# A change to a kernel

A Trainium2 kernel in raw Bass. Each change is traced through the code before it is run; then its result is given, and at the end why.

## The inputs

From the reference program:

~~~python
D_MODEL = 2048
BATCH = 1
SEQ = 512
DEPTH = 1
SGU_WIDTH = D_MODEL
SGU_GROUPS = 8
SGU_GROUP_DIM = SGU_WIDTH // SGU_GROUPS
SGU_CHUNK = 128
GLA_HEADS = 4
GLA_KEY_WIDTH = D_MODEL // 2
GLA_VALUE_WIDTH = D_MODEL
GLA_HEAD_K = GLA_KEY_WIDTH // GLA_HEADS
GLA_HEAD_V = GLA_VALUE_WIDTH // GLA_HEADS
GLA_GATE_RANK = 16
GLA_GATE_TEMP = 16.0
GLA_CHUNK = 64
PEER_HEADS = 8
PEER_N_KEYS = 128
PEER_N_EXPERTS = PEER_N_KEYS * PEER_N_KEYS
PEER_QUERY_DIM = 256
PEER_HALF = PEER_QUERY_DIM // 2
PEER_TOPK = 16
PEER_TOKEN_BLOCK = 64
EPS = 1e-6
IN_SPLIT_SIZES = (SGU_WIDTH, SGU_WIDTH,
                  GLA_KEY_WIDTH, GLA_KEY_WIDTH,
                  GLA_VALUE_WIDTH, GLA_VALUE_WIDTH,
                  GLA_GATE_RANK,
                  D_MODEL, D_MODEL)
IN_WIDTH = sum(IN_SPLIT_SIZES)
kernel_name = "hybrid_sgu_gla_peer_block"
_drawn_inputs = setup_inputs
def setup_inputs(seed: int = 0) -> dict:
    key = jax.random.key(seed)
    ks = jax.random.split(key, 20)
    f32 = jnp.float32
    L, D = DEPTH, D_MODEL
    def nrm(k, shape, scale):
        return jax.random.normal(k, shape, f32) * scale
    return {
        "x": jax.random.normal(ks[0], (BATCH, SEQ, D), f32),
        "g_mix": 1.0 + nrm(ks[1], (L, D), 0.02),
        "w_in": nrm(ks[2], (L, D, IN_WIDTH), D ** -0.5),
        "w_s": nrm(ks[3], (L, SGU_GROUPS, SGU_CHUNK, SGU_CHUNK), SGU_CHUNK ** -0.5),
        "b_s": 1.0 + nrm(ks[4], (L, SGU_GROUPS, SGU_CHUNK), 0.02),
        "ln_v_g": 1.0 + nrm(ks[5], (L, SGU_WIDTH), 0.02),
        "ln_v_b": nrm(ks[6], (L, SGU_WIDTH), 0.02),
        "w_alpha_up": nrm(ks[7], (L, GLA_GATE_RANK, GLA_KEY_WIDTH), GLA_GATE_RANK ** -0.5),
        "b_alpha": nrm(ks[8], (L, GLA_KEY_WIDTH), 0.02),
        "gla_norm_g": 1.0 + nrm(ks[9], (L, GLA_HEAD_V), 0.02),
        "w_branch_a": nrm(ks[10], (L, SGU_WIDTH, D), SGU_WIDTH ** -0.5),
        "w_branch_b": nrm(ks[11], (L, GLA_VALUE_WIDTH, D), GLA_VALUE_WIDTH ** -0.5),
        "w_out": nrm(ks[12], (L, D, D), D ** -0.5),
        "g_ffn": 1.0 + nrm(ks[13], (L, D), 0.02),
        "w_query": nrm(ks[14], (L, D, PEER_HEADS * PEER_QUERY_DIM), D ** -0.5),
        "sub_keys": nrm(ks[15], (L, PEER_HEADS, 2, PEER_N_KEYS, PEER_HALF), PEER_HALF ** -0.5),
        "expert_u": nrm(ks[16], (L, PEER_N_EXPERTS, D), D ** -0.5),
        "expert_v": nrm(ks[17], (L, PEER_N_EXPERTS, D), D ** -0.5),
        "g_final": 1.0 + nrm(ks[18], (D,), 0.02),
    }
def setup_inputs(seed=0):
    import zlib
    import numpy as np
    out = dict(_drawn_inputs(seed))
    spreads = {}
    factors = {'g_mix': 3.481,
     'b_s': 8.0,
     'ln_v_g': 8.0,
     'ln_v_b': 8.0,
     'b_alpha': 8.0,
     'gla_norm_g': 8.0,
     'g_ffn': 8.0,
     'w_query': 6.018,
     'sub_keys': 6.024,
     'expert_u': 6.629,
     'expert_v': 5.993,
     'g_final': 2.841}
    for name, (base, spread) in spreads.items():
        noise = np.random.default_rng([zlib.crc32(name.encode()), seed]).standard_normal(out[name].shape)
        drawn = base * np.exp(spread * noise) if base else spread * noise
        out[name] = __import__('jax').numpy.asarray(drawn.astype(out[name].dtype))
    for name, factor in factors.items():
        out[name] = (out[name] * factor).astype(out[name].dtype)
    return out
~~~

## The kernel

This version passes the check below. Parts that the changes do not touch are left out, as marked.

~~~python
from contextlib import ExitStack, contextmanager
import concourse.bass as bass
from concourse import mybir
F32 = mybir.dt.float32
F32R = mybir.dt.float32r
U32 = mybir.dt.uint32
BF16 = mybir.dt.bfloat16
ALU = mybir.AluOpType
ACT = mybir.ActivationFunctionType
AX_X = mybir.AxisListType.X
P = 128
T = 512
D = 2048
TT = T // P
KT = D // P
BW = 512
NB = D // BW
HEADS = 4
DK, DV = 256, 512
DT = DK // P
CHUNK = 64
NCH = T // CHUNK
GROUPS = 8
RANK = 16
STACK = 80
PH = 8
KEYS = 128
TOPK = 16
ETILES = 128
EG = 4
EPS = 1e-6
GATE_TEMP = 16.0
LOWEST = -3.4e38
WTOK = 4
STAGE_TOK = 32
DENSE_T = 3
DENSE = DENSE_T * P
SLOTS = PH * TOPK
ROW_BUFS = 4
VALUE_BUFS = 8
EXTRA = 32
# ... lines 42 to 48 stand in the diff
TRAIL = ETILES - FIRST_STEP - STEPS * STAGES
PIECES = 4
N_CONST = 7
EXTRA_SLOTS = P // EXTRA
EXTRA_ROWS = SLOTS // EXTRA_SLOTS
LATE = 16
U_ROWS = SLOTS - LATE + EXTRA_ROWS
V_ROWS = LATE + EXTRA_ROWS + SLOTS
WEIGHTED_UNIT = 12
EXTRA_GAP = 2
FIRST_UNIT = 1 + KT + 2 * KT + KT + HEADS * (2 * 2 + 4 + 4) + 4 * KT
N_UNITS = 1 + KT + 2 * KT + KT + HEADS * (2 * 2 + 4 + 4) + 4 * KT + ETILES + ETILES
class Count:
    def __init__(self, start=0):
        self.base, self.k, self.total = start, 0, 0
    def next(self, by=1):
        self.k += by
        self.total += by
        return self.base + self.k
    def now(self, off=0):
        return self.base + (self.k + off)
def positions():
    unit, acc, evac, found = 0, 0, [1] * 4, {}
    for name, units, accs, reads in (
            ("v", KT, 3 * NB, (NB,) * 4), ("gates", 2 * KT, 0, (KT, KT, 0, 0)),
            ("spatial", KT, 0, (KT // 2, KT // 2, 0, 0)),
            ("alow", 1, 0, (0, 0, 1, 0)), ("attention", 12 * HEADS, 6 * HEADS, (3 * HEADS,) * 4),
            ("merge_spatial", KT, 0, (KT // 2, KT // 2, 0, 0)),
            ("merge_attention", KT, 0, (KT // 2, KT // 2, 0, 0)),
            ("residual", KT, 3 * NB, (NB,) * 4), ("query", KT, 0, (KT // 2, KT // 2, 0, 0)),
            ("experts", ETILES, 0, (ETILES // 2, ETILES // 2, 0, 0)),
            ("values", ETILES, (NB - 1) * ETILES, (ETILES,) * 4), ("end", 0, 0, (0,) * 4)):
        found[name] = {"unit": unit, "acc": acc, "evac": list(evac)}
        unit, acc, evac = unit + units, acc + accs, [e + r for e, r in zip(evac, reads)]
    assert unit == N_UNITS
    return found
AT = positions()
@contextmanager
def repeat(eng, n, *counts):
    with eng.Fori(0, n) as i:
        starts = [(c.base, c.k, c.total) for c, _ in counts]
        for c, per in counts:
            c.base, c.k = i * per + (c.base + c.k), 0
        yield i
        for (c, per), (_, _, total) in zip(counts, starts):
            assert c.total - total == per, (c.total - total, per)
    for (c, per), (base, k, total) in zip(counts, starts):
        c.base, c.k, c.total = base + (k + n * per), 0, total + n * per
RING_FROM = FIRST_UNIT + FIRST_STEP
def raw_place(unit):
    if unit < RING_FROM:
        return unit % 2
    turn = (unit - RING_FROM) % 3
    return (RING_FROM + turn) % 2 if turn < 2 else (2 if unit < AT["values"]["unit"] else 3)
def dots_by(unit):
    return min(U_ROWS, max(0, unit - FIRST_STEP) * U_ROWS // (ETILES - FIRST_STEP - 4))
def row_order():
    order, slots, extras = [], 0, 0
    for n in range(U_ROWS):
        if extras < EXTRA_ROWS and slots == 8 + EXTRA_GAP * extras:
            order.append((True, extras))
            extras += 1
        else:
            order.append((False, slots))
            slots += 1
# ... lines 114 to 120 stand in the diff
    return min(V_ROWS, early + max(0, unit - begin) * (V_ROWS - LATE) // (ETILES - 10 - begin))
assert sums_by(WEIGHTED_UNIT + 1) <= LATE + EXTRA_ROWS
def program(nc, x, x_t, weights, g_mix, g_ffn, g_final, w_s_t, b_s, ln_g, ln_b, w_up, b_alpha, norm_g,
            keys_t, g_ffn_row, expert_u, expert_v, out):
    with ExitStack() as ctx:
        place = [nc.sbuf_base + 511 & ~511]
        def at(name, shape, dtype, offset):
            return nc.alloc_sbuf_tensor_at(name, shape, dtype, offset=offset)
        def room(kilobytes):
            start = place[0]
            place[0] += int(kilobytes * 1024)
            return start
        region_x = room(64)
        x_high = at("x_high", [P, TT, KT, P], F32R, region_x)
        x_low = at("x_low", [P, TT, KT, P], F32R, region_x + 32 * 1024)
        raw = at("raw", [P, 2, D], F32, room(16))
        high = at("high", [P, 2, D], F32R, room(16))
        low = at("low", [P, 2, D], F32R, room(16))
        region_a = room(32)
        xa = at("xa", [P, TT, D], F32, region_a)
        region_b = room(32)
        xb = at("xb", [P, TT, D], F32, region_b)
        xt = at("xt", [P, KT, T], F32, region_b)
        xt_squares = at("xt_squares", [P, KT, T], F32, region_a)
        small = room(1.75)
        region_c = room(0)
        end = nc.sbuf_top
        class Region:
            def __init__(self, start, limit):
                self.at, self.limit = start, limit
            def __call__(self, name, shape, dtype=F32):
                n = 2 if dtype == BF16 else 4
                for s in shape[1:]:
                    n *= s
                t = at(name, shape, dtype, self.at)
                self.at += n + 31 & ~31
                assert self.at <= self.limit, (name, self.at, self.limit)
                return t
        c = Region(small, region_c)
        ident = c("ident", [P, P])
        iota = c("iota", [P, KEYS])
        gmix = c("gmix", [P, KT])
        gffn = c("gffn", [P, KT])
        normg = c("normg", [P, DV // P])
        balpha = c("balpha", [P, HEADS * DT])
        squares = c("squares", [P, 2, TT])
        squares_sum = c("squares_sum", [P, TT])
        norm_ms = c("norm_ms", [P, TT])
        norm_root = c("norm_root", [P, TT])
        norm_inv = c("norm_inv", [P, TT])
        wait_at = c("wait_at", [P, 1])
        head_squares = c("head_squares", [P, TT])
        head_ms = c("head_ms", [P, TT])
        head_root = c("head_root", [P, TT])
        head_inv = c("head_inv", [P, TT])
        var = c("var", [P, TT])
        var_root = c("var_root", [P, TT])
        var_inv = c("var_inv", [P, TT])
        c = Region(region_c, end)
        alow_t = c("alow_t", [P, T], F32R)
        scan_keep = c("scan_keep", [P, T])
        att_keep = c("att_keep", [P, P])
        kept = c.at
        lng = c("lng", [P, D])
        lnb = c("lnb", [P, D])
        bs = c("bs", [P, GROUPS, P])
        ws = c("ws", [P, GROUPS, P])
        vstage = c("vstage", [P, TT, 2 * P])
        ws_stage = c("ws_stage", [P, P])
        sgu_act = c("sgu_act", [P, 2, T])
        sgu_sum = c("sgu_sum", [P, T])
        ones, square_sums, inv_row = vstage[:, 0, 0:P], sgu_sum, sgu_act[:, 1, :]
        bn = c("bn", [P, TT, NB, 6])
        mean_var = c("mean_var", [P, TT, 2])
        c = Region(kept, end)
        k_inv = c("k_inv", [P, DT, T])
        k_end = c("k_end", [P, DT, T])
        q_dec = c("q_dec", [P, DT, T])
        q_in = c("q_in", [P, DT, T])
        vals = c("vals", [P, TT, DV])
# ... lines 201 to 236 left out
        assert c.at <= region_c + 17 * 1024
# ... lines 238 to 260 left out
        assert c.at + 4 * 1024 <= skeys_at
# ... lines 262 to 275 left out
        values = at("values", [P, KT, DENSE], F32, region_x + 32 * 1024)
# ... lines 277 to 300 left out
        low_done = sem("low_done")
# ... lines 302 to 406 left out
        def _(sp):
# ... lines 408 to 414 left out
            sp.wait_ge(low_done, unit.next() - 2)
            sp.dma_start(raw[:, 0, :], weights[2]).then_inc(raw_in[0], 16)
            with repeat(sp, (RING_FROM - 3) // 2, (unit, 2)) as i:
                for slot in (1, 0):
                    n = unit.next()
                    sp.wait_ge(low_done, n - 2)
                    src = weights[bass.ds(i * 2 + (4 - slot), 1)].rearrange("a p n -> (a p) n")
                    sp.dma_start(raw[:, slot, :], src).then_inc(raw_in[slot], 16)
            for n in range(RING_FROM, N_UNITS):
# ... lines 424 to 427 left out
                elif place == 2 and before is None:
                    sp.wait_ge(unit_done, FIRST_UNIT + LEAD)
                else:
                    sp.wait_ge(low_done, before + 1)
# ... lines 432 to 438 left out
        def _(pool):
# ... lines 440 to 454 left out
            def low_part(slot, place=None):
                pool.wait_ge(high_done, unit.next())
                rounded = raw[:, slot, :] if place is None else raws[place]
                nc.gpsimd.tensor_tensor(low[:, slot, :], rounded, high[:, slot, :].bitcast(F32),
                                        ALU.subtract).then_inc(low_done, 1)
            unit.next()
            for piece in range(4):
# ... lines 462 to 466 left out
                nc.gpsimd.tensor_tensor(low[:, 0, cols], raw[:, 0, cols], high[:, 0, cols].bitcast(F32),
                                        ALU.subtract).then_inc(first_low if piece < 3 else low_done, 1)
# ... lines 469 to 475 left out
            with repeat(pool, AT["alow"]["unit"] // 2 - 3, (unit, 2)):
# ... lines 477 to 481 left out
            nc.gpsimd.tensor_tensor(halves[1][:, :, RANK:2 * RANK], halves[0][:, :, 0:RANK],
                                    halves[1][:, :, 0:RANK].bitcast(F32), ALU.subtract).then_inc(low_done, 1)
            with repeat(pool, (AT["experts"]["unit"] - 1 - AT["alow"]["unit"]) // 2, (unit, 2)):
# ... lines 485 to 502 left out
            def fetch_v(n):
# ... lines 504 to 508 left out
                else:
                    pool.wait_ge(unit_done, AT["values"]["unit"])
# ... lines 511 to 520 left out
            for n in range(ETILES):
                low_part((n + 1) % 2, raw_place(AT["experts"]["unit"] + n))
                if n == LEAD + 1:
                    pool.wait_ge(listed_done, 1)
                if n > LEAD:
                    wanted = min(U_ROWS, dots_by(n) + ROW_BUFS - 1, fetched_u + (1 if n < LEAD + 4 else 2))
# ... lines 527 to 529 left out
            assert fetched_u == U_ROWS and U_ROWS % ROW_BUFS == 0
            for n in range(ETILES):
                low_part((n + 1) % 2, raw_place(AT["values"]["unit"] + n))
# ... lines 533 to 536 left out
            assert fetched_v == V_ROWS
        @block.scalar
        def _(act):
# ... lines 540 to 607 left out
            start = AT["v"]
# ... lines 609 to 677 left out
            start = AT["gates"]
# ... lines 679 to 700 left out
            done, used = Count(AT["spatial"]["unit"]), Count()
# ... lines 702 to 713 left out
            act.wait_ge(unit_done, AT["attention"]["unit"])
            nc.scalar.activation(alow_t[0:STACK, :], bank[2][0:STACK, :], ACT.Copy).then_inc(alow_rounded, 1)
            act.wait_ge(sgu_done, KT)
            start = AT["attention"]
# ... lines 718 to 833 left out
            read = [Count(AT["merge_spatial"]["evac"][j]) for j in range(2)]
# ... lines 835 to 864 left out
            for t in range(TT):
                act.wait_ge(evac[t], AT["query"]["evac"][t] - 1)
# ... lines 867 to 869 left out
            for t in range(TT):
                act.wait_ge(evac[t], AT["query"]["evac"][t])
# ... lines 872 to 878 left out
            done, scans, used = Count(AT["query"]["unit"]), Count(), Count()
# ... lines 880 to 905 left out
            start = AT["experts"]
# ... lines 907 to 949 left out
            pairs((LEAD - 6) // 2, 6)
# ... lines 951 to 958 left out
            for n in range(TURN):
                expert_unit(n % 2, LEAD + n, high=ring_high)
# ... lines 961 to 972 left out
            def stage_units(s, half, before=True, after=True):
                index = s * STEPS + FIRST_STEP
# ... lines 975 to 1003 left out
            for n in range(TRAIL):
                if n < PIECES:
                    keep_stage(STAGES - 1, 0, n)
                if n == PIECES:
                    act.wait_ge(rows_used, LAST_EXTRA)
# ... lines 1009 to 1096 left out
        def _(dve):
# ... lines 1098 to 1148 left out
            read = [Count(AT["v"]["evac"][t]) for t in range(TT)]
# ... lines 1150 to 1175 left out
            read = [Count(AT["spatial"]["evac"][j]) for j in range(2)]
# ... lines 1177 to 1204 left out
            start = AT["attention"]
# ... lines 1206 to 1296 left out
            done = Count(AT["merge_spatial"]["unit"])
# ... lines 1298 to 1305 left out
            read = [Count(AT["merge_attention"]["evac"][j]) for j in range(2)]
# ... lines 1307 to 1326 left out
            start = AT["residual"]
# ... lines 1328 to 1352 left out
            def top16(values, masked_values, out_v, out_i, last_sem=None):
                take_wait()
                for t in range(TT):
                    ins = nc.vector.max(out_v(t)[:, 0:8], values(t))
                then(ins)
                take_wait()
                for t in range(TT):
                    nc.vector.max_index(out_i(t)[:, 0:8], out_v(t)[:, 0:8], values(t))
                    ins = nc.vector.match_replace(masked_values(t), out_v(t)[:, 0:8], values(t), LOWEST)
# ... lines 1362 to 1459 left out
                    b, uses = n % ROW_BUFS, n // ROW_BUFS + 1
                else:
                    b = (n - U_ROWS) % VALUE_BUFS
                    uses = (n - U_ROWS) // VALUE_BUFS + 1 + (U_ROWS // ROW_BUFS if b < ROW_BUFS else 0)
                dve.wait_ge(rows_in[b], 16 * uses)
                return fetched[b]
            def dot(n):
                extra, which = ROW_ORDER[n] if n < U_ROWS else (False, SLOTS - LATE + n - U_ROWS)
                where = take()
                by, sums = (wide_extra, extra_act) if extra else (wide, slot_act)
                nc.vector.scalar_tensor_tensor(out=where[:], in0=where[:], scalar=1.0, in1=by[:], op0=ALU.mult,
                                               op1=ALU.mult,
                                               accum_out=sums[:, which:which + 1]).then_inc(rows_used, 1)
            def weighted(n):
                first = LATE if n < LATE + EXTRA_ROWS else LATE + EXTRA_ROWS
                w = (extra_weights if first == LATE else slot_w)[:, n - first:n - first + 1]
                where = take()
                dve.wait_ge(rows_used, U_ROWS + n)
                if n == first:
                    nc.vector.tensor_scalar(wide[:], where[:], w, None, ALU.mult).then_inc(rows_used, 1)
                else:
                    nc.vector.scalar_tensor_tensor(out=wide[:], in0=where[:], scalar=w, in1=wide[:], op0=ALU.mult,
                                                   op1=ALU.add).then_inc(rows_used, 1)
                if n == LATE + EXTRA_ROWS - 1:
                    dve.wait_ge(rows_used, U_ROWS + n + 1)
                    nc.vector.tensor_copy(extra_sum[:], wide[:]).then_inc(extra_summed, 1)
                    dve.wait_ge(extra_summed, 1)
            dots = 0
            gate_hits(0)
            dve.wait_ge(extra_saved, 16 * 2)
            for n in range(FIRST_STEP, ETILES):
                at_step = n - FIRST_STEP
                if n == ETILES - 4:
                    dve.wait_ge(extra_acted, 1)
                    then(nc.vector.tensor_tensor(extra_weights[:], extra_act[:], extra_gate[:], ALU.mult))
                if at_step + 1 < STAGES * STEPS:
                    gate_hits(at_step + 1)
                while dots < dots_by(n + 1):
                    dot(dots)
                    dots += 1
                if at_step < STAGES * STEPS:
                    gate_sum(at_step)
            assert dots == U_ROWS
            pairs = [Count(), Count()]
            highs = Count()
            def product(slot):
                dve.wait_ge(pair_in[slot], pairs[slot].next(32))
                acts = act_in[:, slot, :, :].rearrange("p e (s t) -> p e s t", t=STAGE_TOK)
                gates = gates_in[:, slot, :, :, :].rearrange("p s e t -> p e s t")
                nc.vector.tensor_tensor(acts, acts, gates, ALU.mult).then_inc(product_done, 1)
            def product_low(slot):
                dve.wait_ge(ah_done, highs.next())
                nc.vector.tensor_tensor(a_low[slot][:], act_in[:, slot, :, :], a_high[slot][:].bitcast(F32),
                                        ALU.subtract).then_inc(al_done, 1)
            start = AT["values"]
            done, acc = Count(start["unit"]), Count(start["acc"])
            added = 0
            def first_sum(n, t):
                dve.wait_ge(sq_done, 2 * TT + (1 if n == 0 else 2 + n))
                nc.vector.tensor_scalar(norm_ms[:, t:t + 1], squares[:, 0, t:t + 1], 1.0 / D, EPS, ALU.mult,
                                        ALU.add).then_inc(ms_done, 1)
            def gained(t, db):
                cols = slice(db * BW, (db + 1) * BW)
                nc.vector.tensor_tensor(last_rows[t][:, cols], sums[t][:, cols], gfin[:, cols], ALU.mult)
            def last_scale(n, t):
                dve.wait_ge(root_done, TT + n + 1)
                nc.vector.reciprocal(norm_inv[:, t:t + 1], norm_root[:, t:t + 1]).then_inc(inv_done, 1)
                dve.wait_ge(inv_done, n + 1)
                for db in range(NB // 2, NB):
                    cols = slice(db * BW, (db + 1) * BW)
                    nc.vector.scalar_tensor_tensor(out=last_rows[t][:, cols], in0=sums[t][:, cols], scalar=norm_inv[:, t:t + 1],
                                                   in1=gfin[:, cols], op0=ALU.mult, op1=ALU.mult).then_inc(normed, 1)
            def added_again(db, t):
                place, cols = DENSE_T * db + t, slice(db * BW, (db + 1) * BW)
                dve.wait_ge(turned_back, place + 1)
                nc.vector.tensor_tensor(sums[t][:, cols], bank[4 + place % 4][:], sums[t][:, cols],
                                        ALU.add).then_inc(summed, 1)
            def gained_again(db):
                for t in range(DENSE_T):
                    dve.wait_ge(summed, DENSE_T * db + t + 1)
                    gained(t, db)
            product(0)
            product_low(0)
            nc.vector.memset(values[:, :, COLS:DENSE], 0.0)
            for n in range(ETILES):
                slot, db, group = n // EG % 2, n % EG, n // EG
                for dd in range(NB):
                    if dd < NB - 1:
                        dve.wait_ge(acc_done, acc.next())
                    else:
                        dve.wait_ge(unit_done, done.next())
                    where = values[:, NB * db + dd, 0:COLS]
                    if group == 0:
                        nc.vector.tensor_copy(where, bank[dd][:, 0:COLS]).then_inc(evac[dd], 1)
                    else:
                        nc.vector.tensor_tensor(where, bank[dd][:, 0:COLS], where, ALU.add).then_inc(evac[dd], 1)
                    if group < ETILES // EG - 1 and (db, dd) == (0, 1):
                        product(slot ^ 1)
                    if group < ETILES // EG - 1 and (db, dd) == (1, 1):
                        product_low(slot ^ 1)
                    if group == ETILES // EG - 1 and db > 0 and dd == 1:
                        for t in range(DENSE_T):
                            added_again(db - 1, t)
                if group == ETILES // EG - 1 and 0 < db <= NB // 2:
                    gained_again(db - 1)
                if n == WEIGHTED_UNIT:
                    dve.wait_ge(slot_act_done, 1)
                    then(nc.vector.tensor_tensor(slot_w[:], slot_act[:], slot_gate[:], ALU.mult))
                while added < sums_by(n + 1):
                    if added < LATE:
                        dot(U_ROWS + added)
                    else:
                        weighted(added)
                    added += 1
                    if added == V_ROWS:
                        dve.wait_ge(rows_used, U_ROWS + V_ROWS)
                        dve.wait_ge(sums_in, 16)
                        nc.vector.tensor_tensor(sums[DENSE_T][:], wide[:], sums[DENSE_T][:],
                                                ALU.add).then_inc(sparse_done, 1)
                if n == ETILES - 5:
                    dve.wait_ge(gfin_in, 16)
                    first_sum(0, DENSE_T)
                    for part in range(NB // 2):
                        gained(DENSE_T, part)
                if n == ETILES - NB:
                    dve.wait_ge(again_in, 16 * DENSE_T)
                    dve.wait_ge(extra_placed, 1)
                    nc.vector.tensor_tensor(sums[DENSE_T - 1][:], wide[:], sums[DENSE_T - 1][:],
                                            ALU.add).then_inc(extra_added, 1)
                    dve.wait_ge(extra_added, 1)
                if n == ETILES - 3:
                    last_scale(0, DENSE_T)
            for t in range(DENSE_T):
                added_again(NB - 1, t)
                first_sum(t + 1, t)
            for t in range(DENSE_T):
                last_scale(t + 1, t)
        @block.tensor
        def _(pe):
            unit, slot = Count(), 0
            free = [Count() for _ in range(4)]
            filled = Count()
            def weights_ready():
                pe.wait_ge(low_done, unit.next())
            def column(b, tile_waits=None, freeing=False, cols=None):
                nonlocal slot
                weights_ready()
                pe.wait_ge(evac[b], free[b].next())
                for k in range(KT):
                    if tile_waits is not None:
                        pe.wait_ge(xl_done, tile_waits * KT + k + 1)
                    w = slice(k * P, (k + 1) * P)
                    o, xh, xl = bank[b][:], x_high[:, :, k, :], x_low[:, :, k, :]
                    if cols is not None:
                        o, xh, xl = bank[b][:, 0:cols], x_pack[:, k, 0:cols], low_pack[:, k, 0:cols]
                    nc.tensor.matmul(o, high[:, slot, w], xh, start=(k == 0), stop=False)
                    nc.tensor.matmul(o, high[:, slot, w], xl, start=False, stop=False)
                    ins = nc.tensor.matmul(o, low[:, slot, w], xh, start=False, stop=(k == KT - 1))
                    if freeing and k < KT - 1:
                        ins.then_inc(x_free, 1)
                ins.then_inc(unit_done, 1)
                slot ^= 1
            def unpacked_column(b):
                nonlocal slot
                weights_ready()
                pe.wait_ge(evac[b], free[b].next())
# ... lines 1626 to 1695 left out
            def first_unit():
                nonlocal slot
                unit.next()
                for k in range(4):
# ... lines 1700 to 1702 left out
                    else:
                        pe.wait_ge(low_done, 1)
# ... lines 1705 to 1869 left out
            with repeat(pe, (LEAD - PACKED) // 2, *column_pair):
# ... lines 1871 to 1921 left out
            def turn_back(db, dd, newer=0):
                pe.wait_ge(evac[dd], free[dd].now(1 - newer))
                for t in range(DENSE_T):
# ... lines 1925 to 1927 left out
                    ins = nc.tensor.transpose(bank[4 + place % 4][:, dd * P:(dd + 1) * P],
                                              values[:, NB * db + dd, t * P:(t + 1) * P], ident[:])
# ... lines 1930 to 2020 left out
~~~

## The check

Each version is built for the chip and then run in the instruction-level simulator with its race detector on. The run must end, and the outputs must be finite and agree with the reference within bounds. A version can fail by a data race, a semaphore race, a deadlock, NaN or inf, wrong values, a read of memory that it has not written, or a refusal by the build. The simulator fills memory that was never written with NaN and refuses most reads of bytes that still belong to an earlier tile.

## Change 1, to the kernel above

~~~diff
--- before.py
+++ after.py
@@ -42,7 +42,7 @@
 COLS = DENSE - EXTRA
 STAGES = COLS // STAGE_TOK
 STEPS = STAGE_TOK // WTOK
-LEAD = 16
+LEAD = 12
 TURN = 2
 PACKED = 6
 FIRST_STEP = LEAD + TURN
@@ -114,7 +114,7 @@
     return order
 ROW_ORDER = row_order()
 LAST_EXTRA = ROW_ORDER.index((True, EXTRA_ROWS - 1)) + 1
-assert LAST_EXTRA <= dots_by(FIRST_STEP + 76)
+assert LAST_EXTRA <= dots_by(FIRST_STEP + 80)
 def sums_by(unit):
     begin = 1 + LATE // 2
     early = min(LATE, 2 * max(0, unit - 1))
~~~

### Trace

1. Hunk 1 sets `LEAD` from 16 to 12. It moves `FIRST_STEP`, `TRAIL`, `RING_FROM`, `raw_place`, `dots_by`, the raw buffers with `raw_in` and `low_done`, and the pool's `listed_done` wait. Hunk 2 moves the bound in an assert on `LAST_EXTRA` from 76 to 80 steps. No tensor changes shape directly.

2. Constants. COLS = 352, STAGES = 11, STEPS = 8. FIRST_STEP goes 18 to 14 and TRAIL goes 22 to 26. U_ROWS = 144, V_ROWS = 176, FIRST_UNIT = 177 and N_UNITS = 433. `(LEAD - PACKED) // 2` is 3 with no remainder, and `pairs((LEAD - 6) // 2, 6)` is also 3. Both cover experts 6 to 11, and TURN covers 12 and 13. No unit is skipped, and even LEAD keeps the two-slot parity.

3. Does the new assert hold? An extra row enters at slots = 8 + 2·extras. Extra 31 follows 70 slots, so its index is 101 and LAST_EXTRA = 102. `dots_by(94)` = 80·144//110 = 104, which suffices. The old bound of 76 would give 99 and stop the build, so the second hunk is needed. The sums assert does not involve LEAD: `sums_by(13)` stays under 48 when 16 + 4·160//110 = 21.

4. Can ACT wait for ever on `rows_used, LAST_EXTRA`? That wait is in the trail at n = 4, expert 14 + 88 + 4 = 106. DVE issues its 102nd dot while `dots_by(n + 1)` reaches 102, at n = 91 (78·144//110 = 102). This is 15 units earlier, against an old margin of 110 to 93. DVE's `extra_acted` wait stays at n = 124. It closes on these counts.

5. Does the row fetch keep up? At n = 13, 14, 15 the pool fetches one row each, giving 3. At n = 16, min(2 + 3, 3 + 2) = 5; at 17 the total is 6. DVE at n = 14, 15, 16 needs 1, 2 and 3 rows. In the middle, n = 64 allows 65 + 3 = 68 and DVE needs 66. At the last, `dots_by(124)` = 144, so `fetched_u == U_ROWS` holds. The highest fetched row at n is `dots_by(n) + 2`. Its four-buffer predecessor is a dot DVE issues by n - 1, so no future unit is demanded.

6. SP loop: RING_FROM goes 195 to 191. `(191 - 3) // 2` = 94 exactly, so 3 + 188 = 191 units precede the unrolled loop. Unit 191 takes place 1 (predecessor 189), 192 takes place 0 (190), and 193 takes place 2 for the first time. Its wait is `unit_done, FIRST_UNIT + LEAD` = 189, with experts 0 to 11 finished. Unit 194 returns to place 1 behind 191 through `low_done` ≥ 192. These waits require no unit that itself needs the blocked load.

7. The ring phase at the values boundary does change. Values begin at unit 305. Before, (305 - 195) % 3 = 2, so place 3 was used at once and place 2 ended at 302. Now (305 - 191) % 3 = 0: unit 304 uses place 2, 305 uses place 1, 306 uses place 0 and 307 uses place 3. Could place 2 be overwritten while unit 304 is still being split? The printed value-fetch wait is `unit_done` ≥ 305, which includes unit 304. PE waits on its `low_done`, which follows `high_done`, so both raw readers precede that increment.

8. The placement of `raws` and of some values buffers is left out, as are lines 424 to 427. Whether another first writer of place 2 has a weaker guard cannot be decided. The pool obtains the place from `raw_place(AT["values"]["unit"] + n)`, so its reader follows the shift.

9. Could the pool's stop at n = LEAD + 1 deadlock? It issues `low_part` for expert 13 first, then waits for `listed_done`. PE may therefore pass experts 0 to 13, both turn units included. The selection chain is partly left out. No printed dependency asks for expert 14 before listing. Earlier dense work gives selection less time, but waits absorb delay.

10. Stages: indices now begin at 14 + 8s; the last stage ends at 102, and 26 trail units reach 128. DVE starts at FIRST_STEP as well and closes 88 gate steps at n = 101. `keep_stage(STAGES - 1, 0, n)` still has four pieces.

11. No printed fault is met. The riskiest access is place 2 at unit 304; the visible reuse is closed by `pool.wait_ge(unit_done, AT["values"]["unit"])`. The forecast is a pass, with doubt left for hidden aliases and waits around the shifted ring.

Verdict before the run: it passes the check (chance of passing: 69 in 100).

### Result

The version read memory that it had not written, or went out of bounds.

~~~text
RuntimeError: Attempt to read data for sbuf tensor raw_experts_165 (id: 122) accessed memory that's potentially conflicting with
  - values_168 (line 128, 
~~~

## Trying a fix

The message, cut after `values_168 (line 128,`, says that a read of `raw_experts_165` met bytes taken by `values_168`. With `LEAD = 12`, `RING_FROM` is 191, and (304 - 191) % 3 = 2 gives the last expert unit, 304, place 2, likely `raw_experts`. Formerly place 2 ended at unit 302. The first write to `values` is the DVE `memset`, behind `product(0)` and `product_low(0)` only; neither wait shows that unit 304 has been split. The copies into `values` come later, behind `acc_done` of unit 305. Step 7 checked the row fetch, not this writer. The memset must wait until ACT and the pool have read place 2: `unit_done` at 305. A wait there keeps `LEAD` and the ring; moving unit 304 to place 3 could meet live expert data.

~~~diff
--- before.py
+++ after.py
@@ -1541,4 +1541,5 @@
             product(0)
             product_low(0)
+            dve.wait_ge(unit_done, AT["values"]["unit"])
             nc.vector.memset(values[:, :, COLS:DENSE], 0.0)
             for n in range(ETILES):
~~~

PE's last expert increment follows `low_done`, which follows `high_done`, so both readers of place 2 precede the memset. No new deadlock should arise: the next DVE instruction already waits for `acc_done` of unit 305, and the memset signals nobody. `product_low(0)` stays ahead of the wait, so PE gets its operand. What remains is a left-out early values buffer, or a load of the activation pairs, that may also lie over place 2. Chance of passing: 77 in 100.

The patched version passed the check.

The run confirms that ordering the memset behind `unit_done` at 305 cures the fault in the simulator; the patched version was not run on a chip. The wait also covers PE's work on unit 304, slightly more than the split needs, so the memset can no longer overlap the last expert units. `LEAD = 12` and the ring stay. The place of `raw_experts` and the risk in place 3 were guesses at left-out lines.

## Why change 1 failed

What decides the case is that memory may be given a new use only after the last reader of its old content, and between engines that order has to come from a wait or a chain of waits. In this run the simulator's refusal of the read showed that it was broken. The Trainium skill's architecture overview says that engines run in parallel and synchronize only through semaphores. A chip is exposed too wherever the memset's columns meet bytes of place 2, whose placement is left out: zeros could replace weights before the subtraction (not run).

Before the change, the two `high` slots likely protected place 2: ACT cannot refill slot 0 for unit 304 before PE finishes 302, and PE had waited for the low part of 302. This protects the memset only if ACT signals `ah_done` for `product_low(0)` after that refill, and those lines are left out.

The trace in hindsight. Step 7 failed. It found unit 304 in place 2 and asked "Could place 2 be overwritten while unit 304 is still being split?", but tested only Pool's value fetch, whose wait `unit_done` ≥ 305 is sound for that writer. Step 8 put other writers aside, and step 11 wrongly called the visible reuse closed by the Pool wait: the memset into `values` is printed, and that wait does not order it.

The printed `raw_place` abandons place 2 exactly at `AT["values"]["unit"]`, a sign that its memory is reused then. Listing each engine's first writes of the values phase would have exposed the one ahead of the DVE loop. The patched version gives it the bound that Pool's fetch already had.

Step 3 has a slip: the denominator in `sums_by(13)` is 128 - 10 - 9 = 109, not 110; the result 21 stands. The recounted row totals, LAST_EXTRA = 102 and the ring parity of the other steps hold.

To carry over. When a change shifts the phase of a buffer ring, find for each place the last unit before a phase boundary that now uses it, and check that every engine's first write of the next phase to memory that may alias it, memsets ahead of the loop included, is ordered after that unit's last reader, by a wait, a chain of waits or work that the engine has already waited for.
